# A change to a kernel

A Trainium2 kernel in Tile. Each change is traced through the code before it is run; then its result is given, and at the end why.

## The inputs

From the reference program:

~~~python
D_MODEL = 1024
BATCH = 1
SEQ = 1024
DEPTH = 1
D_MIX = D_MODEL
N_MIXERS = 4
GROUP_W = D_MIX // N_MIXERS
HEAD_DIM = 64
N_HEADS_GROUP = GROUP_W // HEAD_DIM
QK_SCALE = HEAD_DIM ** -0.5
POOL_WINDOWS = (2, 4, 8, 16)
POOL_CH = GROUP_W // len(POOL_WINDOWS)
MAX_WINDOW = 16
RWKV_DECAY_LORA = 64
RWKV_A_LORA = 64
RWKV_GATE_LORA = 128
RWKV_COLS = 3 * GROUP_W + RWKV_DECAY_LORA + RWKV_A_LORA + RWKV_GATE_LORA
RWKV_GN_EPS = 64e-5
GLA_GATE_LORA = 16
GLA_GATE_TAU = 16.0
GLA_COLS = 4 * GROUP_W + GLA_GATE_LORA
CHUNK = 64
D_IN = GROUP_W + 4 * GROUP_W + RWKV_COLS + GLA_COLS
D_FF = 2816
NORM_EPS = 1e-6
GATE_FLOOR = 1e-30
kernel_name = 'hymba_style_pool_hgrn2_rwkv7_gla_macaron'
_drawn_inputs = setup_inputs
def setup_inputs(seed: int = 0) -> dict:
    key = jax.random.key(seed)
    ks = jax.random.split(key, 32)
    f32 = jnp.float32
    L, D, G = DEPTH, D_MODEL, GROUP_W
    def dense(k, shape, fan_in):
        return jax.random.normal(k, shape, f32) * fan_in ** -0.5
    def gain(k, shape):
        return 1.0 + 0.1 * jax.random.normal(k, shape, f32)
    def small(k, shape, s):
        return s * jax.random.normal(k, shape, f32)
    return {
        'x': jax.random.normal(ks[0], (BATCH, SEQ, D), f32),
        'norm_ffn1': gain(ks[1], (L, D)),
        'ffn1_w_in': dense(ks[2], (L, D, 2 * D_FF), D),
        'ffn1_w_out': dense(ks[3], (L, D_FF, D), D_FF),
        'norm_mix': gain(ks[4], (L, D)),
        'w_in': dense(ks[5], (L, D, D_IN), D),
        'w_out': dense(ks[6], (L, D_MIX, D), D_MIX),
        'pool_w': dense(ks[7], (L, len(POOL_WINDOWS), POOL_CH, POOL_CH), POOL_CH),
        'pool_b': small(ks[8], (L, G), 0.01),
        'pool_scale': gain(ks[9], (L, G)),
        'hgrn_lb_logits': small(ks[10], (L, G), 0.5),
        'hgrn_norm': gain(ks[11], (L, G)),
        'rwkv_mu': jax.random.uniform(ks[12], (L, RWKV_COLS), f32),
        'rwkv_w0': jax.random.uniform(ks[13], (L, G), f32, -4.0, 0.0),
        'rwkv_w2': dense(ks[14], (L, RWKV_DECAY_LORA, G), RWKV_DECAY_LORA),
        'rwkv_a0': small(ks[15], (L, G), 0.5),
        'rwkv_a2': dense(ks[16], (L, RWKV_A_LORA, G), RWKV_A_LORA),
        'rwkv_g2': dense(ks[17], (L, RWKV_GATE_LORA, G), RWKV_GATE_LORA),
        'rwkv_k_k': 0.85 + small(ks[18], (L, G), 0.1),
        'rwkv_k_a': gain(ks[19], (L, G)),
        'rwkv_r_k': small(ks[20], (L, G), 0.1),
        'rwkv_ln_w': gain(ks[21], (L, G)),
        'rwkv_ln_b': small(ks[22], (L, G), 0.01),
        'gla_w2': dense(ks[23], (L, GLA_GATE_LORA, G), GLA_GATE_LORA),
        'gla_b': small(ks[24], (L, G), 0.5),
        'gla_norm': gain(ks[25], (L, G)),
        'norm_ffn2': gain(ks[26], (L, D)),
        'ffn2_w_in': dense(ks[27], (L, D, 2 * D_FF), D),
        'ffn2_w_out': dense(ks[28], (L, D_FF, D), D_FF),
        'norm_final': gain(ks[29], (D,)),
    }
def setup_inputs(seed=0):
    import zlib
    import numpy as np
    out = dict(_drawn_inputs(seed))
    spreads = {}
    factors = {'pool_b': 8.0, 'rwkv_w2': 2.848, 'rwkv_k_k': 29.744, 'rwkv_ln_b': 26.139}
    for name, (base, spread) in spreads.items():
        noise = np.random.default_rng([zlib.crc32(name.encode()), seed]).standard_normal(out[name].shape)
        drawn = base * np.exp(spread * noise) if base else spread * noise
        out[name] = __import__('jax').numpy.asarray(drawn.astype(out[name].dtype))
    for name, factor in factors.items():
        out[name] = (out[name] * factor).astype(out[name].dtype)
    return out
~~~

## The kernel

This version passes the check below. Parts that the changes do not touch are left out, as marked.

~~~python
import numpy as np
import concourse.bass as bass
import concourse.tile as tile
from concourse import mybir
from concourse.masks import make_identity
F32 = mybir.dt.float32
F32R = mybir.dt.float32r
U32 = mybir.dt.uint32
AF = mybir.ActivationFunctionType
ALU = mybir.AluOpType
AX = mybir.AxisListType
PSUM = bass.MemoryType.PSUM
DRAM = bass.MemoryType.DRAM
P = 128
D = 1024
T = 1024
H = 512
KT = D // P
DFF = 2816
FT = DFF // P
# ... lines 21 to 27 stand in the diff
LAT = dict(vt=1.0, prep=12.0, score=1.7, inv=24.0, m0=0.7, m1=0.8, m2=1.0, m3=1.0, m4=1.0, m5=1.0, ch1=0.8,
           ch2=0.9, ch3=1.1, gn=9.0, gn2=0.8, ga=3.0, fetch=4.0, hg=4.0, z=1.3, lv=1.0, kt=1.0, gs=2.8, go=6.0,
           pool=10.0, decay=2.9, rstd=1.5, consts=14.4, rs0=2.8, rs1=4.2)
C_HQ, C_HF, C_HI, C_HG = 256, 512, 768, 1024
# ... lines 32 to 36 left out
NV = sum(n for _, n in VEC)
GLA_LEVELS = (1, 2, 4, 8, 16, 32)
NCST = P + 64 * len(GLA_LEVELS) + 33
def const_table():
# ... lines 41 to 46 left out
    for i, m in enumerate(GLA_LEVELS):
# ... lines 48 to 56 left out
class PE:
    def __init__(self, tc):
        self.tc, self.nc, self.on, self.last, self.clk = tc, tc.nc, False, None, 0.0
    def _add(self, ins, us):
        if self.on:
            if self.last is not None:
                self.tc.add_manual_dep(ins.ins, self.last.ins.name,
# ... lines 64 to 74 left out
    def transpose(self, out, src, ident):
        n = 1
        for d in out.shape[1:]:
            n *= d
        return self._add(self.nc.tensor.transpose(out, src, ident), max(n * 0.85e-3, 0.03))
# ... lines 80 to 82 left out
class Trunk:
    def __init__(self, tc, ctx, A, out):
# ... lines 85 to 88 left out
        self.cp = ctx.enter_context(tc.tile_pool(name="const", bufs=1))
        self.wp = ctx.enter_context(tc.tile_pool(name="weights", bufs=2))
        self.xp = ctx.enter_context(tc.tile_pool(name="acts", bufs=16))
        self.mm = self.pg = self.px = ctx.enter_context(tc.tile_pool(name="ps", bufs=2, space=PSUM))
        self.flip = 0
        self.dp = ctx.enter_context(tc.tile_pool(name="dram", bufs=1, space=DRAM))
        cp = self.cp
        self.ident = cp.tile([P, P], F32, name="ident")
        make_identity(nc, self.ident)
# ... lines 98 to 107 left out
        nc.vector.memset(self.mhalf, -0.5)
    def wload(self, src, nk, c, splits=2):
        nc = self.nc
        raw = self.wp.tile([P, 1088], F32, name="wraw")
# ... lines 112 to 129 stand in the diff
    def acc3(self, out, pairs, more=False):
        for _ in self.steps3(out, pairs, more):
            pass
    def steps3(self, out, pairs, more=False):
        te = self.te
        n = len(pairs)
        kw = dict(skip_group_check=True) if more else {}
        for i, ((ah, al), (bh, bl)) in enumerate(pairs):
            te.matmul(out, lhsT=ah, rhs=bh, start=i == 0 and not more, stop=False, **kw)
# ... lines 139 to 141 left out
    def split(self, src, scale=None, t=None):
        nc = self.nc
        if t is None:
            t = self.xp.tile([P, 2 * H], F32R, name="xs", bufs=16)
        hi, lo = t[:, 0:H], t[:, H:2 * H]
        if scale is None:
            nc.scalar.copy(hi, src)
            nc.vector.tensor_tensor(lo, src, hi.bitcast(F32), op=ALU.subtract)
        else:
            nc.scalar.activation(hi, src, AF.Identity, scale=scale)
            nc.vector.scalar_tensor_tensor(lo, src, scale, hi.bitcast(F32), op0=ALU.mult, op1=ALU.subtract)
        return hi, lo
    def rtile(self, dt=F32):
        return self.xp.tile([P, 1024], dt, name="gr", bufs=7)
    def gtile(self, dt=F32):
        return self.xp.tile([P, 1024], dt, name="gg", bufs=1)
    def pairs(self):
# ... lines 159 to 174 left out
            t = wk.tile([P, H], F32, name="tmp")
# ... lines 176 to 178 left out
        for _ in self.rstd_steps(h):
            pass
    def rstd_steps(self, h):
        nc, te = self.nc, self.te
        ps = self.px.tile([P, H], F32, name="px")
# ... lines 184 to 190 left out
        pb = self.px.tile([P, H], F32, name="px")
# ... lines 192 to 194 left out
        rb = self.cp.tile([P, H], F32, name="rsb", bufs=2)
# ... lines 196 to 203 left out
    def load_x(self, wk, h, xin):
# ... lines 205 to 209 left out
        nc.vector.tensor_scalar(tok, ss, 1.0 / D, NORM_EPS, op0=ALU.mult, op1=ALU.add)
        nc.gpsimd.tensor_tensor(tok, tok, self.mhalf[:, 0:4], op=ALU.pow)
        pb = self.px.tile([P, H], F32, name="px")
        for j in range(4):
            te.matmul(pb[:, j * P:(j + 1) * P], lhsT=tok[:, j:j + 1].broadcast_to([P, P]), rhs=self.ident,
                      start=True, stop=True)
        rb = self.cp.tile([P, H], F32, name="rsb", bufs=2)
        nc.scalar.copy(rb, pb)
        xg = []
        for k in range(KT):
            ps = self.bank()
            for j in range(4):
                te.transpose(ps[:, j * P:(j + 1) * P], xin[j][:, k * P:(k + 1) * P], self.ident)
            t = wk.tile([P, H], F32, name="tmp")
            nc.vector.scalar_tensor_tensor(t, ps, self.v["g1"][:, k:k + 1], rb, op0=ALU.mult, op1=ALU.mult)
            if k % 2 == 0:
                r = wk.tile([P, 2 * H], F32, name="hx", bufs=3)
                self.xd[k // 2, h] = self.dp.tile([P, 2 * H], F32, name=f"xa{k // 2}_{h}")
            nc.scalar.copy(r[:, k % 2 * H:(k % 2 + 1) * H], ps)
            if k % 2:
                nc.sync.dma_start(self.xd[k // 2, h], r)
            xg.append(t)
        return xg
    def pair_weights(self, wk, w_in, p, off):
        wv = w_in.rearrange("(k p) f -> p k f", p=P)
        ra = self.wp.tile([P, 1088], F32, name="wraw")[:, :KT * P]
        rb = wk.tile([P, KT * P], F32, name="wrawb", bufs=2)
        for i, r in enumerate((ra, rb)):
            o = off + (2 * p + i) * P
            self.nc.sync.dma_start(r.rearrange("p (k c) -> p k c", c=P), wv[:, :, o:o + P])
        return ra, rb
    ORDER7 = (1, 2, 5, 7, 6, 3, 4)
    def left(self, wk, raw, corner=False):
# ... lines 243 to 268 stand in the diff
        b = {n: pool.tile([P, H], F32, name=n) for n, pool in
             (("mm", self.mm), ("pg", self.pg), ("px", self.px), ("pq", self.pq)) if n != "pg" or not corner}
        where = {1: "mm", 6: "mm", 2: "pg", 5: "px", 3: "px", 7: "pq", 4: "pq"}
        kept = {}
        if corner:
            kept[1] = self.tmp(wk)
            nc.sync.dma_start(kept[1], p1)
        def keep(n):
            kept[n] = self.tmp(wk)
            nc.scalar.copy(kept[n], b[where[n]])
        for n, w in zip(self.ORDER7[2 * corner:], self.left(wk, raw, corner)):
            ps = b[where[n]]
            self.acc3(ps, [(w[q], right[n][q]) for q in range(4)], more=n in (3, 4) or n == 6 and not corner)
            if n in (1, 5, 7) or n == 6 and not corner:
                keep(n)
            if n == 2:
                done(0, 0, ps, kept[1])
            elif n == 7:
                nc.gpsimd.tensor_tensor(kept[5], kept[5], kept[7], op=ALU.add)
                if corner:
                    nc.gpsimd.tensor_tensor(kept[5], kept[5], kept[1], op=ALU.add)
            elif n == 6:
                done(1, 1, ps, kept[5])
                if corner:
                    nc.vector.tensor_tensor(kept[1], ps, kept[1], op=ALU.add)
                    kept[6] = kept[1]
            elif n == 3:
                done(0, 1, ps, kept[6])
# ... lines 297 to 303 stand in the diff
            g = self.tmp(wk)
# ... lines 305 to 327 stand in the diff
            self.nc.sync.dma_start(d, x.bitcast(F32))
        put(1, b11)
        put(2, b21)
        t1 = self.sub(b12, b11, b11)
        put(5, t1)
        put(7, self.sub(b22, b12, b12))
        t2 = self.sub(b22, t1, t1)
        put(6, t2)
        put(3, b22)
        put(4, self.sub(b21, t2, t2))
    def put_h(self, u, f, h):
        self.hd[f, h] = self.dp.tile([P, H], F32, name=f"h{self.which}d{f}_{h}")
        self.nc.sync.dma_start(self.hd[f, h], u)
    def tmp(self, wk):
        if self.which == 1:
            return wk.tile([P, H], F32, name="tmp")
        if self.spare is None:
            self.turn = (self.turn + 1) % 8
            t = self.rtile() if self.turn else self.gtile()
            self.spare = t[:, H:2 * H]
            return t[:, 0:H]
        t, self.spare = self.spare, None
        return t
    def sub(self, x, y, out):
        self.nc.vector.tensor_tensor(out, x, y, op=ALU.subtract)
# ... lines 353 to 359 stand in the diff
        first.append(self.pair_weights(wk, w_in, 0, DFF))
        right = {n: [] for n in self.ORDER7}
        x0 = self.load_x(wk, 0, xin0)
        for k in range(KT):
            right[1 if k < 4 else 2].append(self.split(x0[k]))
        g, u = self.pair(wk, first, right, 0)
        for t in (g, g):
            next(t)
        x1 = self.load_x(wk, 1, xin1)
        for t in (u, u):
            next(t)
        T1 = [self.sub(x1[q], x0[q], x0[q]) for q in range(4)]
        right[5] = [self.split(t) for t in T1]
        next(g)
        next(u)
        T3 = [self.sub(x1[4 + q], x1[q], x1[q]) for q in range(4)]
        right[7] = [self.split(t) for t in T3]
        next(g)
        next(u)
        T2 = [self.sub(x1[4 + q], T1[q], T1[q]) for q in range(4)]
        right[6] = [self.split(t, t=self.rtile(F32R) if q < 3 else self.gtile(F32R)) for q, t in enumerate(T2)]
        next(g)
        next(u)
        right[3] = [self.split(x1[4 + q], t=self.rtile(F32R)) for q in range(4)]
        next(g)
        next(u)
        T4 = [self.sub(x0[4 + q], T2[q], T2[q]) for q in range(4)]
        right[4] = [self.split(t, t=wk.tile([P, 2 * H], F32R, name="xe", bufs=4)) for t in T4]
        for t in (g, u):
            for _ in t:
# ... lines 390 to 396 stand in the diff
        self.norm_new()
        for k in range(KT):
            for h in range(2):
                self.norm_tile(wk, gname, k, h)
    def norm_new(self):
        self.xs = [[None, None] for _ in range(KT)]
        self.rs, self.rt, self.sq = [None, None], [None, None], [None, None]
    def norm_tile(self, wk, gname, k, h):
        self.xs[k][h] = self.split(self.x[k, h], self.v[gname][:, k:k + 1])
# ... lines 406 to 412 stand in the diff
        raws = [self.pair_weights(wk, w_in, 0, o) for o in (0, DFF)]
        x0 = [self.x[k, 0] for k in range(KT)]
        x1 = [self.x[k, 1] for k in range(KT)]
        g, u = self.pair(wk, raws, right, 0, self.p1[0])
        def both():
            next(g)
            next(u)
# ... lines 420 to 424 left out
        right[5] = [self.split(t) for t in T1]
        both()
        for k in range(4, KT):
            norm(k)
        T3 = [self.sub(x1[4 + q], x1[q], x1[q]) for q in range(4)]
        right[7] = [self.split(t) for t in T3]
        both()
        T2 = [self.sub(x1[4 + q], T1[q], T1[q]) for q in range(4)]
        more = lambda: wk.tile([P, 2 * H], F32R, name="xe", bufs=12)
        right[6] = [self.split(t, t=more()) for t in T2]
        both()
        right[3] = [self.split(x1[4 + q], t=more()) for q in range(4)]
        both()
        T4 = [self.sub(x0[4 + q], T2[q], T2[q]) for q in range(4)]
        right[4] = [self.split(t, t=more()) for t in T4]
# ... lines 440 to 450 stand in the diff
        self.p1[p] = []
        got = []
        for o in (0, DFF):
            w = self.wload([(wv[:, :, o + 2 * p * P:o + (2 * p + 1) * P], 0, None)], KT, P)
            a, c = self.bank(), self.bank()
            self.acc3(a, [(w[q], self.right[1][q]) for q in range(4)])
            both = wk.tile([P, 2 * H], F32, name="hx", bufs=3)
            k1, t = both[:, 0:H], both[:, H:2 * H]
            nc.scalar.copy(k1, a)
            self.keep_p1(k1, p)
            self.acc3(c, [(w[4 + q], self.right[2][q]) for q in range(4)])
            nc.vector.tensor_tensor(t, c, k1, op=ALU.add)
            got.append(t)
        nc.scalar.activation(got[0], got[0], AF.Silu)
        nc.vector.tensor_tensor(got[1], got[1], got[0], op=ALU.mult)
        self.put_h(got[1], 2 * p, 0)
    def keep_p1(self, t, p):
# ... lines 468 to 521 stand in the diff
                    t = tmp()
                    nc.scalar.activation(t, ps, AF.Identity, scale=0.5)
                    return t
                def onto(t, ps):
# ... lines 526 to 546 stand in the diff
                        else:
# ... lines 548 to 554 stand in the diff
                    else:
# ... lines 556 to 602 stand in the diff
                es.append(wk.tile([P, 2 * H], F32, name="xe", bufs=12))
            return es[-1][:, q % 2 * H:(q % 2 + 1) * H]
        self.etile = etile
        spare = []
        def tmp():
            if not spare:
# ... lines 609 to 654 stand in the diff
        self.final_norm(wk, 7, acc[7])
    def final_sum(self, wk, tt, c, a):
        if c == 0:
            self.ss[tt] = wk.tile([P, 2], F32, name="fss", bufs=8)
        t = wk.tile([P, 2 * H], F32, name="hx", bufs=3)[:, 0:H]
        self.nc.scalar.activation(t, a, AF.Square, accum_out=self.ss[tt][:, c:c + 1])
    def final_norm(self, wk, tt, a):
        nc = self.nc
        ss = self.ss[tt]
        r = wk.tile([P, 1], F32, name="frs", bufs=2)
        nc.gpsimd.tensor_tensor(r, ss[:, 0:1], ss[:, 1:2], op=ALU.add)
# ... lines 666 to 673 stand in the diff
        A, tc, nc = self.A, self.tc, self.nc
        with tc.tile_pool(name="f1", bufs=16) as wk:
            with tc.tile_pool(name="pq", bufs=2, space=PSUM) as self.pq:
                self.ffn1_in(wk, A["ffn1_w_in"][0])
# ... lines 678 to 682 left out
        with tc.tile_pool(name="f2", bufs=2) as wk:
            with tc.tile_pool(name="pq", bufs=2, space=PSUM) as self.pq:
                self.ffn2_in(wk, A["ffn2_w_in"][0])
                self.ffn2_out(wk, A["ffn2_w_out"][0])
    def mixers(self):
        tc = self.tc
        with tc.tile_pool(name="mc", bufs=1) as mc, tc.tile_pool(name="mx", bufs=2) as mx, \
                tc.tile_pool(name="po", bufs=1, space=PSUM) as po, \
                tc.tile_pool(name="py", bufs=1, space=PSUM) as py:
            self.mc, self.mx, self.po, self.py = mc, mx, po, py
            self.spill()
            self.pd, self.stored, self.xe, self.xl, self.hd, self.p1, self.which = {}, {}, {}, {}, {}, {}, 2
            self.plan()
            self.weave()
            self.w_out()
    def weave(self):
        te = self.te
        te.on, te.last, te.clk = True, None, 0.0
        consts = self.mix_consts()
        next(consts)
        self.threads = [Thread(self.rstd_steps(0), LAT["rs0"]), Thread(self.rstd_steps(1), LAT["rs1"]), Thread(self.ysplit()), Thread(consts, LAT["consts"]), Thread(self.rwkv()), Thread(self.gates())]
        dense = self.dense_stream()
        while True:
# ... lines 706 to 714 left out
        te.on = False
    def step(self, t):
# ... lines 717 to 732 left out
        for i, (_, body) in enumerate(jobs):
# ... lines 734 to 736 left out
    def plan(self):
        nc, v, mx = self.nc, self.v, self.mx
        on = {}
# ... lines 740 to 743 left out
                s = mx.tile([P, 528], F32, name="raw", bufs=2)[:, :H]
# ... lines 745 to 748 left out
            s = mx.tile([P, 528], F32, name="raw", bufs=2)[:, :H]
# ... lines 750 to 758 left out
        def plain(key, c0, post=None, hs=(0, 1)):
# ... lines 760 to 866 left out
        self.xd = {}
# ... lines 868 to 881 left out
    def fetch(self, tag, *key, bufs=4):
        t = self.mx.tile([P, H], F32, name=tag, bufs=bufs)
        self.nc.sync.dma_start(t, self.pd[key])
        return t
# ... lines 886 to 890 left out
    def wtok(self, c0, ga):
# ... lines 892 to 894 left out
        for kh in range(2):
            ks = slice(kh * 4, kh * 4 + 4)
            src = [(wv[:, ks, c0:c0 + 256], 0, 256)]
# ... lines 898 to 902 left out
        ps = self.mm.tile([P, H], F32, name="mm")
        yield from self.steps3(ps, [(w[k], self.xs[k][h]) for k in range(KT)])
        return ps
    def dense_p(self, w, key, hs, post=None):
# ... lines 907 to 913 left out
    def dense_mixed(self, w, j, key, hs, post=None):
        nc = self.nc
        for h in hs:
            ps = yield from self.dense(w, h)
            raw = self.mx.tile([P, 528], F32, name="raw", bufs=2)
# ... lines 919 to 930 left out
    def dense_tok(self, w, key, ga, hs):
        nc, te = self.nc, self.te
        n = 256 + (16 if ga is not None else 0)
        for h in hs:
            v = [self.stile().rearrange("p (j c) -> p j c", j=4) for _ in range(2)]
            gt = self.mx.tile([P, 4, 16], F32, name="gat", bufs=2) if ga is not None else None
            for j in range(4):
# ... lines 938 to 940 left out
                for pr in range(2):
                    nc.scalar.activation(v[pr][:, j], ps[:, pr * P:(pr + 1) * P], AF.Identity,
                                         scale=self.rt[h][:, j:j + 1])
# ... lines 944 to 951 left out
        ps = self.px.tile([P, H], F32, name="px")
        for j in range(4):
            te.transpose(ps[0:16, j * P:(j + 1) * P], gt[:, j], self.ident)
        g = self.mx.tile([P, 528], F32, name="raw", bufs=2)
# ... lines 956 to 959 left out
            ps = self.px.tile([P, H], F32, name="px")
            te.matmul(ps, lhsT=self.glaw[0:16, pr * P:(pr + 1) * P], rhs=g[0:16, :H], start=True, stop=True)
            l = self.mx.tile([P, 528], F32, name="raw", bufs=2)[:, :H]
# ... lines 963 to 975 left out
    def rwkv_unit(self, pr, h):
# ... lines 977 to 985 left out
        ps = self.px.tile([P, H], F32, name="px")
        te.matmul(ps, lhsT=self.w2a2[0:64, cs], rhs=wa[0:64], start=True, stop=True)
        sg = self.ttile()
        nc.scalar.activation(sg[:, :H], ps, AF.Sigmoid, bias=col("w0"))
        ps = self.px.tile([P, H], F32, name="px")
        te.matmul(ps, lhsT=self.w2a2[64:128, cs], rhs=wa[64:128], start=True, stop=True)
# ... lines 992 to 1005 left out
        ps = self.px.tile([P, H], F32, name="px")
# ... lines 1007 to 1030 left out
        ps = self.px.tile([P, H], F32, name="px")
# ... lines 1032 to 1042 left out
        for c2 in range(4):
            ps = self.px.tile([P, 4, P], F32, name="px")
            hd = c2 // 2
# ... lines 1046 to 1062 left out
            ps = self.px.tile([P, 4, P], F32, name="px")
# ... lines 1064 to 1067 left out
        ps = self.px.tile([P, H], F32, name="px")
# ... lines 1069 to 1075 left out
        ps = self.py.tile([P, H], F32, name="py")
# ... lines 1077 to 1155 left out
        ps = self.px.tile([P, H], F32, name="px")
        te.matmul(ps, lhsT=self.g2[:, cs], rhs=xg, start=True, stop=True)
        nc.scalar.copy(t[:, :H], ps)
        yield LAT["gn2"]
        ps = self.px.tile([P, H], F32, name="px")
# ... lines 1161 to 1164 left out
    def inverse(self, Ak):
# ... lines 1166 to 1182 left out
        xd = self.dp.tile([64, 16, 16], F32, name="xd", bufs=2)
# ... lines 1184 to 1194 left out
            ps = self.px.tile([P, H], F32, name="px")
# ... lines 1196 to 1200 left out
        ps = self.px.tile([P, H], F32, name="px")
# ... lines 1202 to 1208 left out
        ps = self.px.tile([P, H], F32, name="px")
# ... lines 1210 to 1221 left out
        ps = self.px.tile([P, 16, 32], F32, name="px")
# ... lines 1223 to 1226 left out
        ps = self.px.tile([P, 16, 32], F32, name="px")
# ... lines 1228 to 1231 left out
        ps = self.px.tile([P, 16, 32], F32, name="px")
# ... lines 1233 to 1242 left out
    def attend(self, pr, h, q, k, la, V, S):
# ... lines 1244 to 1254 left out
        def queries(i):
            m, nb, qv, kv, cv = views(i)
# ... lines 1257 to 1267 left out
        ps = self.px.tile([P, H], F32, name="px")
# ... lines 1269 to 1274 left out
        for i, m in enumerate(levels):
            m, nb, qv, kv, cv = views(i)
# ... lines 1277 to 1291 left out
        ps = self.pg.tile([P, 4, P], F32, name="pg")
# ... lines 1293 to 1297 left out
        ps = self.pg.tile([P, H], F32, name="pg")
# ... lines 1299 to 1310 left out
        for hd in range(2):
# ... lines 1312 to 1337 left out
        ps = self.pg.tile([P, H], F32, name="pg")
        for j in range(4):
            te.transpose(ps[:, j * P:(j + 1) * P], o[:, j * P:(j + 1) * P], self.ident)
        nc.vector.tensor_tensor(gate, ps, gate, op=ALU.mult)
# ... lines 1342 to 1395 left out
    def dense_pool(self, wt, tl, hs):
        nc, mx = self.nc, self.mx
        for h in hs:
            ps = yield from self.dense(wt, h)
            raw = mx.tile([P, 528], F32, name="raw", bufs=2)
# ... lines 1401 to 1409 left out
            src, lo = raw, 0
            done = {}
            for ps_, sh in seq:
# ... lines 1413 to 1418 left out
                src = dst
# ... lines 1420 to 1432 left out
        ps = self.px.tile([P, H], F32, name="px")
        te.matmul(ps, lhsT=self.pw[:, tl], rhs=w, start=True, stop=True)
# ... lines 1435 to 1451 left out
    def wout_early(self, w, n):
# ... lines 1453 to 1457 left out
        x = self.mx.tile([P, 528], F32, name="raw", bufs=2)[:, :H]
        nc.sync.dma_start(x, self.xd[n // 2, 0][:, n % 2 * H:(n % 2 + 1) * H])
        ps = self.mm.tile([P, H], F32, name="mm")
        yield from self.steps3(ps, [(w[k], self.ys[k]) for k in self.ORDER])
        nc.vector.tensor_tensor(x, ps, x, op=ALU.add)
        self.xe[n] = self.dp.tile([P, H], F32, name=f"xe{n}")
# ... lines 1464 to 1474 left out
    def corner_sum(self, w, p):
        nc = self.nc
        t, b = [], []
        for o in (0, 4):
            b.append(self.mm.tile([P, H], F32, name="mm"))
# ... lines 1480 to 1482 left out
        for ps in b:
# ... lines 1484 to 1489 left out
        self.p1[p] = []
        t = yield from self.corner_sum(w, p)
        self.eg = self.mx.tile([P, 528], F32, name="raw", bufs=2)[:, :H]
# ... lines 1493 to 1497 left out
    def w_out(self):
# ... lines 1499 to 1505 left out
        self.right = {1: [], 2: []}
        self.sq[1] = None
        for n in range(KT):
# ... lines 1509 to 1513 left out
            self.acc3(ps, [(w[k], ys[k]) for k in self.ORDER])
            nc.vector.tensor_tensor(x, ps, x, op=ALU.add)
            self.xl[n] = self.dp.tile([P, H], F32, name=f"xl{n}")
            nc.sync.dma_start(self.xl[n], x)
# ... lines 1518 to 1526 left out
            self.right[1 + n // 4].append(self.split(x0))
        self.rstd(1)
def host_layout(inp):
    f = lambda n: np.ascontiguousarray(inp[n])
    col = lambda a: np.ascontiguousarray(np.asarray(a).reshape(-1, P).T)
    src = {"g1": "norm_ffn1", "gm": "norm_mix", "g2": "norm_ffn2", "mu": "rwkv_mu", "pool_b": "pool_b",
# ... lines 1533 to 1535 left out
    arr = {"vec": np.concatenate([col(inp[src[n]]) for n, _ in VEC], axis=1)}
    arr["cst"] = const_table()
    arr["msk"] = arr["cst"][:, P:P + 64 * len(GLA_LEVELS)].astype(np.int32).view(np.uint32)
    arr["norm_final"] = np.asarray(inp["norm_final"]).reshape(1, D)
    for n in ("x", "ffn1_w_in", "ffn1_w_out", "w_in", "w_out", "pool_w", "rwkv_w2", "rwkv_a2", "rwkv_g2",
              "rwkv_ln_w", "gla_w2", "ffn2_w_in", "ffn2_w_out"):
        arr[n] = f(n)
    return {k: np.ascontiguousarray(v) for k, v in arr.items()}
def kernel(**inputs):
    from contextlib import ExitStack
# ... lines 1546 to 1552 stand in the diff
        arrays[f"in_{n}"] = a
    out = nc.dram_tensor("out", (1, T, D), F32, kind="ExternalOutput").ap()
    with tile.TileContext(nc) as tc, ExitStack() as ctx:
        Trunk(tc, ctx, A, out).run()
    r = _run(nc, [arrays], core_ids=[0])
    return r.results[0]["out"]
~~~

## The check

Each version is built for the chip and then run in the instruction-level simulator with its race detector on. The run must end, and the outputs must be finite and agree with the reference within bounds. A version can fail by a data race, a semaphore race, a deadlock, NaN or inf, wrong values, a read of memory that it has not written, or a refusal by the build. The simulator fills memory that was never written with NaN and refuses most reads of bytes that still belong to an earlier tile. Tile gives a tile its slot at its first write; tiles of one tag take their slots in the order in which the code first writes them, while other ready work may be reordered; a deadlock over slots is found when the kernel is built. The race detector takes semaphore waits and drains, with what follows from them, as order. Queue order serves between TensorE's matmuls and transposes, except in the row-tile case below; on another engine it does not order a compute instruction's write after an earlier compute instruction's read, whatever the distance. It also counts as data races, when nothing orders them, two engines on one PSUM bank and 32-partition quadrant, reads included; two matmuls from different row tiles of one tiling mode into one bank and quadrant; and two Pool instructions in which different Q7 cores both read or both write the same 16 partitions, the cores being counted from each operand's start partition. A wait on an engine's compute instruction covers its earlier compute instructions. Most reads of SBUF or PSUM bytes last written under another tensor's name are refused, padding included.

## Change 1, to the kernel above

~~~diff
--- before.py
+++ after.py
@@ -21,7 +21,9 @@
 NORM_EPS = 1e-6
 GN_EPS = 64e-5
 GATE_FLOOR = 1e-30
-CORNERS, MORE, STRASSEN, URGENT = 4, 2, 9, 80
+CORNERS, MORE, URGENT = 4, 4, 80
+PLAIN = {1: FT // 2 - 1, 2: 0}
+ORDER2 = (0, 1, 8, 2, 3, 9, 4, 5, 6, 7, 10)
 RC = float(np.exp(-0.5))
 JOBS = ("wa rkv0 gv gqk0 gqk1 hi rkv1 hfq0 gg0 hfq1 gg1 xg hg0 hg1 pool0 pool1",
         "wa rkv0 gv gg0 gqk0 gqk1 rkv1 hfq0 hfq1 hi gg1 xg hg0 hg1 pool0 pool1")
@@ -112,18 +114,15 @@
         rv = raw[:, :nk * c].rearrange("p (k c) -> p k c", c=c)
         for ap, off, n in src:
             nc.sync.dma_start(rv[:, :, off:off + (n or c)], ap)
-        step = nk // splits
-        res = []
+        hi, lo = self.wtiles()
+        n = nk * c // splits
         for s in range(splits):
-            hi = self.wp.tile([P, 544], F32R, name="whi", bufs=4)
-            lo = self.wp.tile([P, 544], F32R, name="wlo", bufs=4)
-            sl = slice(s * step * c, (s + 1) * step * c)
-            n = step * c
-            nc.scalar.copy(hi[:, :n], raw[:, sl])
-            nc.vector.tensor_tensor(lo[:, :n], raw[:, sl], hi[:, :n].bitcast(F32), op=ALU.subtract)
-            for j in range(step):
-                res.append((hi[:, j * c:(j + 1) * c], lo[:, j * c:(j + 1) * c]))
-        return res
+            sl = slice(s * n, (s + 1) * n)
+            nc.scalar.copy(hi[:, sl], raw[:, sl])
+            nc.vector.tensor_tensor(lo[:, sl], raw[:, sl], hi[:, sl].bitcast(F32), op=ALU.subtract)
+        return [(hi[:, j * c:(j + 1) * c], lo[:, j * c:(j + 1) * c]) for j in range(nk)]
+    def wtiles(self):
+        return self.wp.tile([P, 1088], F32R, name="whi", bufs=2), self.wp.tile([P, 1088], F32R, name="wlo", bufs=2)
     def bank(self):
         self.flip ^= 1
         return self.mm.tile([P, H], F32, name="mm" if self.flip else "pg")
@@ -243,26 +242,25 @@
         nc = self.nc
         ra, rb = raw
         a11, a12, a21, a22 = ra[:, 0:H], ra[:, H:2 * H], rb[:, 0:H], rb[:, H:2 * H]
-        def add(x, y, op):
-            t = wk.tile([P, H], F32, name="wsum", bufs=3)
-            nc.vector.tensor_tensor(t, x, y, op=op)
-            return t
-        def halves(a):
-            hi = self.wp.tile([P, 544], F32R, name="whi", bufs=4)
-            lo = self.wp.tile([P, 544], F32R, name="wlo", bufs=4)
-            nc.scalar.copy(hi[:, :H], a)
-            nc.vector.tensor_tensor(lo[:, :H], a, hi[:, :H].bitcast(F32), op=ALU.subtract)
-            return [(hi[:, j * P:(j + 1) * P], lo[:, j * P:(j + 1) * P]) for j in range(4)]
+        def operands(a, n):
+            hi, lo = self.wtiles()
+            nc.scalar.copy(hi[:, :n * H], a)
+            nc.vector.tensor_tensor(lo[:, :n * H], a, hi[:, :n * H].bitcast(F32), op=ALU.subtract)
+            for o in range(0, n * H, H):
+                yield [(hi[:, o + j * P:o + (j + 1) * P], lo[:, o + j * P:o + (j + 1) * P]) for j in range(4)]
         if not corner:
-            yield halves(a11)
-            yield halves(a12)
-        s1 = add(a21, a22, ALU.add)
-        yield halves(s1)
-        s2 = add(s1, a11, ALU.subtract)
-        yield halves(add(a11, a21, ALU.subtract))
-        yield halves(s2)
-        yield halves(add(a12, s2, ALU.subtract))
-        yield halves(a22)
+            yield from operands(ra[:, 0:2 * H], 2)
+        s13 = wk.tile([P, 2 * H], F32, name="wsum", bufs=3)
+        s1, s3 = s13[:, 0:H], s13[:, H:2 * H]
+        nc.vector.tensor_tensor(s1, a21, a22, op=ALU.add)
+        nc.vector.tensor_tensor(s3, a11, a21, op=ALU.subtract)
+        yield from operands(s13, 2)
+        s24 = wk.tile([P, 2 * H], F32, name="wsum", bufs=3)
+        s2, s4 = s24[:, 0:H], s24[:, H:2 * H]
+        nc.vector.tensor_tensor(s2, s1, a11, op=ALU.subtract)
+        nc.vector.tensor_tensor(s4, a12, s2, op=ALU.subtract)
+        yield from operands(s24, 2)
+        yield from operands(rb[:, H:2 * H], 1)
     def seven(self, wk, raw, right, done, p1=None):
         nc = self.nc
         corner = p1 is not None
@@ -297,7 +295,7 @@
             elif n == 4:
                 done(1, 0, ps, kept[6])
             yield
-    def pair(self, wk, raws, right, p, p1=(None, None)):
+    def pair(self, wk, raws, right, p, p1=(None, None), keep=None):
         nc = self.nc
         gate, us = {}, {}
         def gated(i, h, ps, other):
@@ -305,23 +303,29 @@
             nc.vector.tensor_tensor(g, ps, other, op=ALU.add)
             nc.scalar.activation(g, g, AF.Silu)
             gate[i, h] = g
+        plain = p == PLAIN[self.which]
         def up(i, h, ps, other):
             u = us[i, h] = self.tmp(wk)
             nc.vector.tensor_tensor(u, ps, other, op=ALU.add)
             nc.vector.tensor_tensor(u, u, gate[i, h], op=ALU.mult)
-            if p >= STRASSEN:
+            if plain and keep is None:
                 self.put_h(u, 2 * p + i, h)
+            elif plain:
+                keep[i, h] = self.split(u)
         def ups():
-            if p1[0] is not None and p < STRASSEN:
+            if p1[0] is not None and not plain:
                 us[0, 0] = self.tmp(wk)
                 nc.sync.dma_start(us[0, 0], self.hd[2 * p, 0])
             yield from self.seven(wk, raws[1], right, up, p1[1])
-            if p < STRASSEN:
-                self.put_seven(wk, us, p)
+            if not plain:
+                self.put_seven(wk, us, p, keep)
         return self.seven(wk, raws[0], right, gated, p1[0]), ups()
-    def put_seven(self, wk, us, p):
+    def put_seven(self, wk, us, p, keep):
         b11, b12, b21, b22 = us[0, 0], us[0, 1], us[1, 0], us[1, 1]
         def put(n, t):
+            if keep is not None:
+                keep[p, n] = self.split(t)
+                return
             x = wk.tile([P, 2 * H], F32R, name="hx", bufs=3)
             self.split(t, t=x)
             d = self.hs[p, n] = self.dp.tile([P, 2 * H], F32, name=f"hs{self.which}_{p}_{n}")
@@ -353,7 +357,7 @@
         return out
     def ffn1_in(self, wk, w_in):
         nc = self.nc
-        self.xd, self.hd, self.hs, self.which = {}, {}, {}, 1
+        self.xd, self.hd, self.hs, self.kept, self.which = {}, {}, {}, {}, 1
         xin0 = self.fetch_x([wk.tile([P, D], F32, name="xe", bufs=4) for _ in range(4)], 0)
         first = [self.pair_weights(wk, w_in, 0, 0)]
         xin1 = self.fetch_x([self.rtile() for _ in range(4)], 1)
@@ -390,7 +394,7 @@
                 pass
         for p in range(1, FT // 2):
             raws = [self.pair_weights(wk, w_in, p, o) for o in (0, DFF)]
-            for t in self.pair(wk, raws, right, p):
+            for t in self.pair(wk, raws, right, p, keep=self.kept if p == PLAIN[1] else None):
                 for _ in t:
                     pass
     def norm_operands(self, wk, gname):
@@ -406,7 +410,7 @@
         self.sumsq_add(wk, h, self.x[k, h])
     def ffn2_in(self, wk, w_in):
         nc = self.nc
-        self.which, self.spare, self.turn, self.hs = 2, None, 0, {}
+        self.which, self.spare, self.turn, self.hs, self.kept = 2, None, 0, {}, {}
         right = self.right
         for p in range(CORNERS, CORNERS + MORE):
             self.corner(wk, w_in, p)
@@ -440,11 +444,19 @@
         for t in (g, u):
             for _ in t:
                 pass
-        for p in range(1, FT // 2):
+        for p in ORDER2[1:]:
             raws = [self.pair_weights(wk, w_in, p, o) for o in (0, DFF)]
-            for t in self.pair(wk, raws, right, p, self.p1.get(p, (None, None))):
-                for _ in t:
-                    pass
+            last = p == FT // 2 - 1
+            g, u = self.pair(wk, raws, right, p, self.p1.get(p, (None, None)), self.kept if last else None)
+            for _ in g:
+                pass
+            if last:
+                for n in self.ORDER7:
+                    t = self.xp.tile([P, 2 * H], F32R, name="xs", bufs=16)
+                    self.fetch_hs(t, p - 1, n)
+                    self.kept[p - 1, n] = (t[:, 0:H], t[:, H:2 * H])
+            for _ in u:
+                pass
     def corner(self, wk, w_in, p):
         nc = self.nc
         wv = w_in.rearrange("(k p) f -> p k f", p=P)
@@ -468,54 +480,66 @@
         d = self.dp.tile([P, H], F32, name=f"p1_{p}_{len(self.p1[p])}")
         self.nc.sync.dma_start(d, t)
         self.p1[p].append(d)
-    def out_seven(self, wk, w_out, slot, tmp):
+    def fetch_hs(self, t, p, n):
+        self.tc.keep_in_program_order(self.nc.sync.dma_start(t.bitcast(F32), self.hs[p, n]))
+    def ahead(self, slot, pairs):
+        hs = {}
+        def steps():
+            for n in self.ORDER7:
+                for r, p in enumerate(pairs):
+                    t = slot()
+                    self.fetch_hs(t, p, n)
+                    hs[n, r] = (t[:, 0:H], t[:, H:2 * H])
+                    yield
+        return hs, steps()
+    def out_seven(self, wk, w_out, slot, tmp, blocks, hs, early, before=None, after=None):
         nc = self.nc
         wo = w_out.rearrange("(f p) d -> p f d", p=P)
         E = [None] * 4
-        blocks = [(0, STRASSEN % 2)] if STRASSEN % 2 else []
-        blocks += [(b, 2) for b in range(STRASSEN % 2, STRASSEN, 2)]
-        def weights(b0, nb, q):
+        nb, n = 2, 2 * P
+        two = lambda t: t[:, :2 * n].rearrange("p (j r c) -> p j r c", j=2, c=P)
+        def fetch(b0, q):
             raw = self.wp.tile([P, 1088], F32, name="wraw")[:, :nb * 512]
-            nc.sync.dma_start(raw.rearrange("p (f c) -> p f c", c=256),
-                              wo[:, 2 * b0:2 * b0 + 2 * nb, q * 256:(q + 1) * 256])
+            self.tc.keep_in_program_order(nc.sync.dma_start(
+                raw.rearrange("p (f c) -> p f c", c=256), wo[:, 2 * b0:2 * b0 + 2 * nb, q * 256:(q + 1) * 256]))
+            return raw
+        def weights(raw):
             a = raw.rearrange("p (r j i c) -> p i j r c", j=2, i=2, c=P)
-            n = nb * P
-            two = lambda t: t[:, :2 * n].rearrange("p (j r c) -> p j r c", j=2, c=P)
-            def halves(src, m):
-                hi = self.wp.tile([P, 544], F32R, name="whi", bufs=4)
-                lo = self.wp.tile([P, 544], F32R, name="wlo", bufs=4)
-                v = lambda t: two(t) if m == 2 else two(t)[:, 0]
+            def halves(src, m, at, tiles):
+                hi, lo = [t[:, at:at + m * n] for t in tiles]
+                v = lambda t: t.rearrange("p (j r c) -> p j r c", j=m, c=P)
                 nc.scalar.copy(v(hi), src)
                 nc.vector.tensor_tensor(v(lo), src, v(hi).bitcast(F32), op=ALU.subtract)
                 return [[(hi[:, k * n + r * P:k * n + (r + 1) * P], lo[:, k * n + r * P:k * n + (r + 1) * P])
                          for r in range(nb)] for k in range(m)]
-            yield from halves(a[:, 0], 2)
-            s13 = wk.tile([P, H], F32, name="wsum", bufs=3)
-            s24 = wk.tile([P, H], F32, name="wsum", bufs=3)
+            tiles = self.wtiles()
+            yield from halves(a[:, 0], 2, 0, tiles)
+            s = wk.tile([P, 2 * H], F32, name="wsum", bufs=3)
+            s13, s24 = s[:, 0:H], s[:, H:2 * H]
             s1, s3, s2, s4 = two(s13)[:, 0], two(s13)[:, 1], two(s24)[:, 0], two(s24)[:, 1]
             nc.vector.tensor_tensor(s1, a[:, 1, 0], a[:, 1, 1], op=ALU.add)
             nc.vector.tensor_tensor(s3, a[:, 0, 0], a[:, 1, 0], op=ALU.subtract)
-            yield from halves(two(s13), 2)
+            yield from halves(two(s13), 2, 2 * n, tiles)
             nc.vector.tensor_tensor(s2, s1, a[:, 0, 0], op=ALU.subtract)
             nc.vector.tensor_tensor(s4, a[:, 0, 1], s2, op=ALU.subtract)
-            yield from halves(two(s24), 2)
-            yield from halves(a[:, 1, 1], 1)
-        i = 0
-        for b0, nb in blocks:
-            hs = {}
-            for n in self.ORDER7:
-                for r in range(nb):
-                    t = slot(i)
-                    i += 1
-                    nc.sync.dma_start(t.bitcast(F32), self.hs[b0 + r, n])
-                    hs[n, r] = (t[:, 0:H], t[:, H:2 * H])
-            if b0 == 0:
-                self.load_acc()
-            last = b0 + nb == STRASSEN
+            tiles = self.wtiles()
+            yield from halves(two(s24), 2, 0, tiles)
+            yield from halves(a[:, 1, 1:2], 1, 2 * n, tiles)
+        for i, b0 in enumerate(blocks):
+            last = i == len(blocks) - 1
+            nhs, load = ({}, iter(())) if last else self.ahead(slot, (blocks[i + 1], blocks[i + 1] + 1))
+            done = 0
             for q in range(4):
+                if i == 0 and before is not None:
+                    before(q)
+                raw = fetch(b0, q)
+                while done < (early * (q + 1) // 3 if q < 3 else 99):
+                    done += 1
+                    if next(load, self) is self:
+                        done = 99
                 na, nb_ = 2 * q, 2 * q + 1
                 x = self.x
-                b = {n: pool.tile([P, H], F32, name=n) for n, pool in
+                b = {n_: pool.tile([P, H], F32, name=n_) for n_, pool in
                      (("mm", self.mm), ("pg", self.pg), ("px", self.px), ("pq", self.pq))}
                 where = {1: "mm", 6: "mm", 2: "pg", 5: "px", 3: "px", 7: "pq", 4: "pq"}
                 def half(ps):
@@ -526,21 +550,21 @@
                     nc.vector.scalar_tensor_tensor(t, ps, 0.5, t, op0=ALU.mult, op1=ALU.add)
                 def plus(t, y, eng=nc.gpsimd):
                     eng.tensor_tensor(t, t, y, op=ALU.add)
-                for n, w in zip(self.ORDER7, weights(b0, nb, q)):
-                    ps = b[where[n]]
-                    self.acc3(ps, [(w[r], hs[n, r]) for r in range(nb)], more=n in (3, 4, 6))
-                    if n == 1:
+                for m, w in zip(self.ORDER7, weights(raw)):
+                    ps = b[where[m]]
+                    self.acc3(ps, [(w[r], hs[m, r]) for r in range(nb)], more=m in (3, 4, 6))
+                    if m == 1:
                         p1 = half(ps)
-                    elif n == 2:
+                    elif m == 2:
                         onto(x[na, 0], ps)
                         plus(x[na, 0], p1)
-                    elif n == 5:
+                    elif m == 5:
                         p5 = half(ps)
-                    elif n == 7:
+                    elif m == 7:
                         p7 = half(ps)
                         plus(p5, p7)
                         plus(x[nb_, 1], p5)
-                    elif n == 6:
+                    elif m == 6:
                         if E[q] is None:
                             E[q] = self.etile(wk, q)
                             nc.scalar.activation(E[q], ps, AF.Identity, scale=0.5)
@@ -548,7 +572,7 @@
                             onto(E[q], ps)
                         if last:
                             plus(x[nb_, 1], E[q])
-                    elif n == 3:
+                    elif m == 3:
                         onto(x[na, 1], ps)
                         if last:
                             plus(x[na, 1], E[q])
@@ -556,47 +580,51 @@
                         onto(x[nb_, 0], ps)
                         if last:
                             plus(x[nb_, 0], E[q], nc.vector)
+                    if last and q == 3 and after is not None:
+                        after(m)
+            hs = nhs
     def ffn1_out(self, wk, w_out):
-        nc = self.nc
+        nc, tc = self.nc, self.tc
         wo = w_out.rearrange("(f p) d -> p f d", p=P)
         self.x = self.pairs()
-        def load_acc():
-            for k2 in range(KT // 2):
-                for h in range(2):
-                    self.x[2 * k2, h]
-                    nc.sync.dma_start(self.x["t", k2, h], self.xd[k2, h])
-        self.load_acc = load_acc
         self.etile = lambda wk, q: wk.tile([P, H], F32, name="tmp")
-        def slot(i):
-            if i % 14 < 11:
-                return self.xp.tile([P, 2 * H], F32R, name="xs", bufs=16)
-            return wk.tile([P, 2 * H], F32R, name="xe", bufs=4)
-        self.out_seven(wk, w_out, slot, lambda: wk.tile([P, H], F32, name="tmp"))
-        def h_tile(f, h):
-            t = wk.tile([P, H], F32, name="tmp")
-            nc.sync.dma_start(t, self.hd[f, h])
-            return self.split(t)
-        b0, nb = 2 * STRASSEN, FT - 2 * STRASSEN
-        hs = [[h_tile(f, h) for h in range(2)] for f in range(b0, b0 + nb)]
+        count = [0]
+        def slot():
+            i = count[0]
+            count[0] += 1
+            if i % 14 in (5, 12, 13):
+                return wk.tile([P, 2 * H], F32R, name="xe", bufs=4)
+            return self.xp.tile([P, 2 * H], F32R, name="xs", bufs=16)
+        f0 = 2 * PLAIN[1]
+        hs, load = self.ahead(slot, (0, 1))
+        def wraw(n):
+            raw = self.wp.tile([P, 1088], F32, name="wraw")[:, :512]
+            tc.keep_in_program_order(nc.sync.dma_start(raw.rearrange("p (f c) -> p f c", c=256),
+                                                       wo[:, f0:f0 + 2, n * P:(n + 2) * P]))
+            return raw
         for n in range(0, KT, 2):
-            w = self.wload([(wo[:, b0:b0 + nb, n * P:(n + 2) * P], 0, None)], nb, 256)
+            raw = wraw(n)
+            for h in range(2):
+                self.x[n, h]
+                tc.keep_in_program_order(nc.sync.dma_start(self.x["t", n // 2, h], self.xd[n // 2, h]))
+            for _ in range(4):
+                next(load, None)
+            hi, lo = self.wtiles()
+            nc.scalar.copy(hi[:, :512], raw)
+            nc.vector.tensor_tensor(lo[:, :512], raw, hi[:, :512].bitcast(F32), op=ALU.subtract)
             for c in range(2):
                 for h in range(2):
                     ps = self.bank()
-                    self.acc3(ps, [((w[f][0][:, c * P:(c + 1) * P], w[f][1][:, c * P:(c + 1) * P]), hs[f][h])
-                                   for f in range(nb)])
+                    o = lambda i: slice(i * 256 + c * P, i * 256 + (c + 1) * P)
+                    self.acc3(ps, [((hi[:, o(i)], lo[:, o(i)]), self.kept[i, h]) for i in range(2)])
                     x = self.x[n + c, h]
                     nc.vector.scalar_tensor_tensor(x, ps, 0.5, x, op0=ALU.mult, op1=ALU.add)
+        self.out_seven(wk, w_out, slot, lambda: wk.tile([P, H], F32, name="tmp"), (0, 2, 4, 6, 8), hs, 6)
     def ffn2_out(self, wk, w_out):
-        nc = self.nc
+        nc, tc = self.nc, self.tc
         wo = w_out.rearrange("(f p) d -> p f d", p=P)
         self.ss = {}
         self.x = self.pairs()
-        def load_acc():
-            for n in range(KT):
-                for h in range(2):
-                    nc.sync.dma_start(self.x[n, h], (self.xl if h else self.xe)[n])
-        self.load_acc = load_acc
         es = []
         def etile(wk, q):
             if q % 2 == 0:
@@ -609,46 +637,55 @@
                 t = wk.tile([P, 2 * H], F32, name="hx", bufs=3)
                 spare.extend((t[:, H:2 * H], t[:, 0:H]))
             return spare.pop()
-        def slot(i):
-            if i % 14 < 9:
-                return self.xp.tile([P, 2 * H], F32R, name="xs", bufs=16)
-            return wk.tile([P, 2 * H], F32R, name="xe", bufs=12)
-        self.out_seven(wk, w_out, slot, tmp)
-        gf = wk.tile([P, D], F32, name="xe", bufs=12)
+        count = [0]
+        def slot():
+            i = count[0]
+            count[0] += 1
+            if 2 <= i % 28 < 12:
+                return wk.tile([P, 2 * H], F32R, name="xe", bufs=12)
+            return self.xp.tile([P, 2 * H], F32R, name="xs", bufs=16)
+        def load_acc(q):
+            for n in (2 * q, 2 * q + 1):
+                for h in range(2):
+                    tc.keep_in_program_order(nc.sync.dma_start(self.x[n, h], (self.xl if h else self.xe)[n]))
+        acc = [[None, None] for _ in range(8)]
+        tiles = {}
+        def token_major(tt, c):
+            h, j = tt // 4, tt % 4
+            if c == 0:
+                tiles[tt] = wk.tile([P, D], F32, name="xe", bufs=12)
+            ps = self.px.tile([P, H], F32, name="px")
+            for k in range(4):
+                nc.tensor.transpose(ps[:, k * P:(k + 1) * P], self.x[c * 4 + k, h][:, j * P:(j + 1) * P], self.ident)
+            acc[tt][c] = tiles[tt][:, c * H:(c + 1) * H]
+            nc.scalar.copy(acc[tt][c], ps)
+        def after(m):
+            i = self.ORDER7.index(m)
+            token_major(i, 0)
+            if i == 6:
+                token_major(7, 0)
+        f0 = 2 * PLAIN[2]
+        p0 = FT // 2 - 2
+        hs = {(n, r): self.kept[p0 + r, n] for n in self.ORDER7 for r in range(2)}
+        self.out_seven(wk, w_out, slot, tmp, (p0, 1, 3, 5, 7), hs, 12, load_acc, after)
+        gf = wk.tile([P, D], F32, name="wrawb", bufs=2)
         nc.scalar.dma_start(gf, self.A["norm_final"].broadcast_to([P, D]))
         self.gf = gf
-        acc = [[None, None] for _ in range(8)]
-        def token_major(h):
-            for j in range(4):
-                tile_ = wk.tile([P, D], F32, name="xe", bufs=12)
-                for c in range(2):
-                    ps = self.px.tile([P, H], F32, name="px")
-                    for k in range(4):
-                        nc.tensor.transpose(ps[:, k * P:(k + 1) * P], self.x[c * 4 + k, h][:, j * P:(j + 1) * P],
-                                            self.ident)
-                    t = tile_[:, c * H:(c + 1) * H]
-                    nc.scalar.copy(t, ps)
-                    acc[h * 4 + j][c] = t
         def h_tile(f, h):
             t = tmp()
             nc.sync.dma_start(t, self.hd[f, h])
             return self.split(t)
-        def out_tile(tt, c, hs, w):
-            h, j = tt // 4, tt % 4
-            ps = self.bank()
-            self.acc3(ps, [((hs[f][h][0][:, j * P:(j + 1) * P], hs[f][h][1][:, j * P:(j + 1) * P]), w[f])
-                           for f in range(len(w))])
-            nc.vector.scalar_tensor_tensor(acc[tt][c], ps, 0.5, acc[tt][c], op0=ALU.mult, op1=ALU.add)
-        b0, nb = 2 * STRASSEN, FT - 2 * STRASSEN
-        hs = [[h_tile(f, h) for h in range(2)] for f in range(b0, b0 + nb)]
-        token_major(0)
-        token_major(1)
+        hp = [[h_tile(f, h) for h in range(2)] for f in (f0, f0 + 1)]
         for c in range(2):
-            w = []
-            for f in range(0, nb, 2):
-                w += self.wload([(wo[:, b0 + f:b0 + f + 2, c * H:(c + 1) * H], 0, None)], 2, H)
+            w = self.wload([(wo[:, f0:f0 + 2, c * H:(c + 1) * H], 0, None)], 2, H, 1)
             for tt in range(8):
-                out_tile(tt, c, hs, w)
+                h, j = tt // 4, tt % 4
+                if c == 0:
+                    token_major(tt, 1)
+                ps = self.bank()
+                self.acc3(ps, [((hp[f][h][0][:, j * P:(j + 1) * P], hp[f][h][1][:, j * P:(j + 1) * P]), w[f])
+                               for f in range(2)])
+                nc.vector.scalar_tensor_tensor(acc[tt][c], ps, 0.5, acc[tt][c], op0=ALU.mult, op1=ALU.add)
                 self.final_sum(wk, tt, c, acc[tt][c])
                 if c == 1 and tt > 0:
                     self.final_norm(wk, tt - 1, acc[tt - 1])
@@ -666,8 +703,13 @@
         nc.gpsimd.tensor_scalar(r, r, 1.0 / D, NORM_EPS, op0=ALU.mult, op1=ALU.add)
         nc.gpsimd.tensor_tensor(r, r, self.mhalf[:, 0:1], op=ALU.pow)
         for c in range(2):
-            fin = nc.vector.scalar_tensor_tensor(a[c], a[c], r, self.gf[:, c * H:(c + 1) * H], op0=ALU.mult, op1=ALU.mult)
-            self.tc.keep_in_program_order(fin)
+            g = self.gf[:, c * H:(c + 1) * H]
+            if c == 0 or tt == 7:
+                self.tc.keep_in_program_order(
+                    nc.vector.scalar_tensor_tensor(a[c], a[c], r, g, op0=ALU.mult, op1=ALU.mult))
+            else:
+                nc.scalar.activation(a[c], a[c], AF.Identity, scale=r)
+                nc.gpsimd.tensor_tensor(a[c], a[c], g, op=ALU.mult)
             eng = nc.sync if c == 0 else nc.scalar
             eng.dma_start(self.out[0, tt * P:(tt + 1) * P, c * H:(c + 1) * H], a[c])
     def run(self, mix=True):
@@ -1546,7 +1588,7 @@
     import concourse.bacc as _bacc
     from concourse.bass_utils import run_bass_kernel_spmd as _run
     arr = host_layout({k: np.asarray(v) for k, v in inputs.items()})
-    nc = _bacc.Bacc("TRN2", target_bir_lowering=False, num_devices=1)
+    nc = _bacc.Bacc("TRN2", target_bir_lowering=False, num_devices=1, dynamic_dma_scratch_size=8192)
     A, arrays = {}, {}
     for n, a in arr.items():
         A[n] = nc.dram_tensor(f"in_{n}", a.shape, mybir.dt.from_np(a.dtype), kind="ExternalInput").ap()
~~~

### Trace

1. Hunks in order.
- Constants: `MORE` 2→4, `STRASSEN` removed, `PLAIN = {1: 10, 2: 0}`, `ORDER2` added.
- `wload`, `wtiles`: "whi"/"wlo" become [128,1088] with bufs=2, one pair per call.
- `left`: `operands` splits two operands per pair of weight tiles; "wsum" becomes [128,1024], bufs=3.
- `pair`, `put_seven`: `keep` holds splits in "xs" instead of DRAM.
- `ffn1_in`: `kept` for p=10.
- `ffn2_in`: `ORDER2`; the last pair fetches `hs[9,n]` into "xs".
- `fetch_hs`, `ahead`, `out_seven`: blocks of two pairs, prefetch of the next block, `keep_in_program_order`, `before`/`after`.
- `ffn1_out`: plain pair first, new `slot`, `early` 6.
- `ffn2_out`: new `slot`, `load_acc(q)`, `token_major` on "px", `gf` moves to "wrawb".
- `final_norm`: c=1 on ScalarE and GpSimd, except at tt=7.
- `Bacc`: DMA scratch 8192.

2. Space. "whi": 4×2176 B becomes 2×4352 B, equal. "wsum" grows from 3×2048 to 3×4096 B, 6144 B more per partition in f1 and in f2. The scratch shrinks from 16 KiB (the Trainium skill, "SBUF — State Buffer") to 8 KiB, freeing 8192 B. Net 2048 B gained. The absolute total cannot be formed. Whether any left-out GpSimd DMA needs the larger ring is not shown.

3. Indices in `left`. The yield order is a11, a12, s1, s3, s2, s4, a22, the old order, matching `ORDER7`. s2 = s1−a11 and s4 = a12−s2 as before. s13 and s24 are two of three "wsum" slots. In `left` each weight pair is read only by matmuls traced before the pair two later is written. `wload` indexes `j*c` in one tile, up to 1088 columns. `wtok` calls it twice (kh=0,1), which fills both slots where four halves filled four before: same occupancy.

4. "xs" in `ffn1_in`. right[1], [2], [5], [7] take 16 allocations, all 16 slots. At p=10 the four `keep` splits need slots. In the up `seven`, the first `done` is at n=2, after the last matmuls on right[1] (n=1). Those four slots are released, and all four kept tiles land there. No cycle.

5. "xs" in `ffn1_out`, modulo 16. Kept = allocations 16..19. Per block, 11 "xs" and 3 "xe" (i=5,12,13). Block A: 20..30, replacing right[2], [5], [7], all dead. Block B: 31..41. With `early` 6, q=0,1,2 load 2, 4, 6 tiles: i=0..4 are 31..35, replacing allocation 15 and the kept tiles, last read in the plain loop; i=5 is the fourth "xe" slot. At q=3 the rest load: i=6,7 replace A's n=1 tiles, i=8,9 A's n=2, i=10,11 A's i=4 (n=5) and i=6 (n=7), i=12,13 A's "xe" i=5 and i=12. All these are read by q=3 matmuls. Can the waiting loads block a DMA that those matmuls need? `raw = fetch(b0, q)` is traced before the loads, and no other DMA feeds q=3. The wait is acyclic. Block C's early five "xs" (42..46) replace 26..30 of A, dead by then, and its early "xe" replaces A's i=13. The pattern repeats to block 8, which has an empty `load`.

6. Order in the plain loop. Weight DMA n, x loads, four `hs` loads: 16 calls cover 14 loads. The x loads use `pairs()`, whose body is left out; its tiles are presumably those that held right[3] and right[6], dead after `ffn1_in`. "wraw" slot n waits on the split of n−4, which needs only earlier DMAs. `o(i)` = i*256 + c*128 matches `"p (f c)"` with c=256; f0=20, and `kept[i,h]` holds f=20+i. Blocks (0,2,4,6,8) cover pairs 0..9.

7. FFN2 coverage. Plain pair 0; blocks (9,1,3,5,7) cover 9,10,1..8. `hs[n,r] = kept[9+r,n]` against `wo` rows 18..21: consistent. `ORDER2` runs 9 before 10, so `hs[9,n]` is written. `p1` exists for p<8; for p=1..7 `hd[2p,0]` comes from the corners. For p=0, `hd[0,0]` comes from the left-out corner code, and the other three from `put_h`.

8. "xs" at the last pair of `ffn2_in`. right[1],[2] come from `w_out` (8), right[5],[7] follow: positions 0..15. The seven fetches take positions 0..6, so they wait on right[1] and three of right[2], which the up pass of p=10 reads at n=1 and n=2. Does the up pass need a DMA queued behind them? `raws` are traced before. p=10 has no `p1`, so no corner DMA. `put_seven` with `keep` issues none. The queue wait clears once n=2 runs. The seven splits take positions 7..13, free after n=7. With p=10 not plain, `up` allocates no "xs" in between.

9. Slots in `ffn2_out`. Block 1: i=0,1 "xs" (positions 14,15, dead), i=2..11 ten "xe" of 12, i=12,13 "xs" at q=3, replacing kept[9,1] and kept[10,1]. E takes two "xe": es[0] is written at q=0 (n=6), es[1] at q=2. Order: 2 loads, es0, 4 loads, 4 loads, es1: 12, exactly full. Block 3, i=14..27, all "xs": twelve early, in the slots of the remaining kept tiles, dead after block 9; positions 14,15 at q=3 replace block 1's n=1 tiles. Block 5: i%28=0,1 take the slots of block 1's n=4 tiles, dead, ten "xe" reuse block 1's slots, the last two wait at q=3 on block 3's n=1 tiles. Block 7 repeats block 3. Eight token tiles then reuse the ten dead "xe". This needs allocation from a free pool for long-lived E, as the earlier code's `i % 14 < 9` mix with E already exercised. No deadlock follows.

10. `load_acc(q)` loads x[2q], x[2q+1] before their first `onto` in block 9. The `pairs()` and `rtile` tiles are shared with `tmp` of `ffn2_in`, whose last readers are `put_seven` splits that need no later DMA.

11. `after(m)` at last block, q=3, transposes x[0..3,h], final since q=1. It takes a new "px" tile with bufs=2 while `b["px"]` is live. Tags: `b["px"]` carries name "px". After m=1, tt=0 writes slot A; after m=2, tt=1 slot B; `b["px"]` is first written at m=5, after A's copy releases it. tt=2.. alternate on the one other slot while b["px"] lives to m=3. Each is released by its own `nc.scalar.copy`. But `b["px"]` was created earlier and is written later; slots go at first write, which closes it. Distinct live tiles, distinct banks.

12. `token_major(tt,1)` reads x[4..7] after `out_seven` ends, and precedes c=1. `gf` in "wrawb" is [128,1024] fp32, matching the tag. `h_tile` splits take four "xs" after block 7's release. `wload(...,2,H,1)`: n=1024. `final_norm`: `scale=r` is a [128,1] SBUF operand; the GpSimd multiply is all SBUF from partition 0. "frs" with bufs=2 releases after the activation.

13. `halves` views. n=256; m=2 at 0 or 512, m=1 at 512: within 1088. `a[:,1,1:2]` is [P,1,r,c], matching v with j=1. Accesses have three free dimensions, as before.

14. Weighing. No certain fault was found. The riskiest new access is the prefetch into "xs" at the last pair of `ffn2_in`, closed by `raws = [self.pair_weights(...)]` being traced ahead of it. Remaining risks are the exactly full "xe" count and the unformed space total. The forecast is a pass.

Verdict before the run: it passes the check (chance of passing: 66 in 100).

### Result

The version passed the check. It also gave the right result on a Trainium2 chip.

## Why change 1 passed

A near version deadlocked:

~~~text
DeadlockException: Deadlock detected!
Tile wraw_701 (needed by I-703, InstDMACopy from kernel.py::238) is waiting for a slot of tag 'wraw' (without tag= or offset=, a tile's tag is its name) of pool 'weights' (bufs=2); all of that tag's slots are held by wraw_106, wraw_94.
Tile wrawb_702 (needed by I-704, InstDMACopy from kernel.py::238) is waiting for a slot of tag 'wrawb' (without tag= or offset=, a tile's tag is its name) of pool 'f1' (bufs=2); all of that tag's slots are held by wrawb_107, wrawb_95.
[cut]
~~~

From that version to this one:

~~~diff
--- before.py
+++ after.py
@@ -251,10 +251,11 @@
         if not corner:
             yield from operands(ra[:, 0:2 * H], 2)
-        s13 = wk.tile([P, 2 * H], F32, name="wsum", bufs=2)
-        s24 = wk.tile([P, 2 * H], F32, name="wsum", bufs=2)
-        s1, s3, s2, s4 = s13[:, 0:H], s13[:, H:2 * H], s24[:, 0:H], s24[:, H:2 * H]
+        s13 = wk.tile([P, 2 * H], F32, name="wsum", bufs=3)
+        s1, s3 = s13[:, 0:H], s13[:, H:2 * H]
         nc.vector.tensor_tensor(s1, a21, a22, op=ALU.add)
         nc.vector.tensor_tensor(s3, a11, a21, op=ALU.subtract)
         yield from operands(s13, 2)
+        s24 = wk.tile([P, 2 * H], F32, name="wsum", bufs=3)
+        s2, s4 = s24[:, 0:H], s24[:, H:2 * H]
         nc.vector.tensor_tensor(s2, s1, a11, op=ALU.subtract)
         nc.vector.tensor_tensor(s4, a12, s2, op=ALU.subtract)
@@ -514,5 +515,5 @@
             tiles = self.wtiles()
             yield from halves(a[:, 0], 2, 0, tiles)
-            s = wk.tile([P, 2 * H], F32, name="wsum", bufs=2)
+            s = wk.tile([P, 2 * H], F32, name="wsum", bufs=3)
             s13, s24 = s[:, 0:H], s[:, H:2 * H]
             s1, s3, s2, s4 = two(s13)[:, 0], two(s13)[:, 1], two(s24)[:, 0], two(s24)[:, 1]
@@ -592,7 +593,7 @@
             i = count[0]
             count[0] += 1
-            if i % 14 < 11:
-                return self.xp.tile([P, 2 * H], F32R, name="xs", bufs=16)
-            return wk.tile([P, 2 * H], F32R, name="xe", bufs=4)
+            if i % 14 in (5, 12, 13):
+                return wk.tile([P, 2 * H], F32R, name="xe", bufs=4)
+            return self.xp.tile([P, 2 * H], F32R, name="xs", bufs=16)
         f0 = 2 * PLAIN[1]
         hs, load = self.ahead(slot, (0, 1))
@@ -641,7 +642,7 @@
             i = count[0]
             count[0] += 1
-            if i % 14 < 9:
-                return self.xp.tile([P, 2 * H], F32R, name="xs", bufs=16)
-            return wk.tile([P, 2 * H], F32R, name="xe", bufs=12)
+            if 2 <= i % 28 < 12:
+                return wk.tile([P, 2 * H], F32R, name="xe", bufs=12)
+            return self.xp.tile([P, 2 * H], F32R, name="xs", bufs=16)
         def load_acc(q):
             for n in (2 * q, 2 * q + 1):
~~~

The printed deadlock turns on the count of "wsum" slots. In `ffn1_in` the generators `g` and `u` are stepped in turn, so two `left` generators are open at once, each with an `s13` and an `s24`. The rule: a tile takes its slot at its first write, as the check says, and keeps it until its last reader is done.

`s13` is last read by `nc.vector.tensor_tensor(s2, s1, a11, op=ALU.subtract)`, the instruction that first writes `s24`. At pair 0 the writes run: g's `s13`, u's `s13`, g's `s24`, u's `s24`. With `bufs=2` the two `s13` tiles hold both slots, g's `s24` needs a third, and each `s13` can be freed only by an `s2` write that has no slot. `name="wsum", bufs=3` gives g's `s24` the third slot; that write frees g's `s13`, and u's `s24` takes it.

The near version's message names tiles downstream: wraw_701 and wrawb_702 wait on wraw_106, wraw_94, wrawb_107 and wrawb_95. These are likely the pair-0 weights of g and u, whose reads of `a11`, `a12` and `a22` sit at or behind the stuck `s2`. The message is cut and its printed part does not name "wsum". The passing kernel before the change also had `bufs=3` on that tag.

The trace in hindsight. The outcome was reached without testing the place where the near version deadlocked. Step 3 counted "two of three 'wsum' slots" for one generator; with `g` and `u` interleaved four tiles are in play and three are live at the peak. Steps 5, 8 and 9 closed the prefetch risks.

Step 11 holds, though "alternate on the one other slot" is loose: `b["px"]` is last read by `onto(x[na, 1], ps)` at m=3, so tt=2, 3 and 4 use the other slot one after another.

Steps 6, 7 and 10 rested on left-out lines; step 9 leaned on the earlier code. The result settles the space total, the full "xe" count and the smaller scratch.

To carry over. When a change merges or resizes the tiles of a tag used by generators that are stepped in turn, count the live tiles over all open generators. An instruction that reads one tile and first writes another of the same tag needs a slot for both.
